# A change to a kernel

A Trainium2 kernel in Tile. Each change is traced through the code before it is run; then its result is given, and at the end why.

## The inputs

From the reference program:

~~~python
D_MODEL = 4096
BATCH = 1
SEQ = 256
DEPTH = 1
MIX_WIDTH = D_MODEL
ML_HEADS = 8
ML_DV = MIX_WIDTH // 2 // ML_HEADS
ML_DQK = ML_DV // 2
ML_WIDTH = ML_HEADS * ML_DV
ML_QK_WIDTH = ML_HEADS * ML_DQK
ML_CHUNK = 64
ML_CONV = 4
NSA_HEADS = 16
NSA_HD = (MIX_WIDTH - ML_WIDTH) // NSA_HEADS
NSA_GROUPS = 4
NSA_HPG = NSA_HEADS // NSA_GROUPS
NSA_WIDTH = NSA_HEADS * NSA_HD
NSA_KV_WIDTH = NSA_GROUPS * NSA_HD
CMP_STRIDE = 16
CMP_LEN = 2 * CMP_STRIDE
CMP_HIDDEN = 2 * NSA_HD
SEL_LEN = 64
SEL_TOPK = 16
SEL_QBLOCK = 64
WIN = 512
WIN_QBLOCK = 128
N_BRANCH = 3
REL_BUCKETS = 32
REL_MAX_DIST = 128
PLE_DIM = 256
EPS = 1e-6
NEG_INF = -1e30
FORCE_SCORE = 1e4
IN_SPLITS = (ML_QK_WIDTH, ML_QK_WIDTH, ML_WIDTH, ML_WIDTH, ML_WIDTH, ML_HEADS, ML_HEADS,
             NSA_WIDTH, NSA_KV_WIDTH, NSA_KV_WIDTH, NSA_KV_WIDTH, NSA_KV_WIDTH,
             NSA_KV_WIDTH, NSA_KV_WIDTH, NSA_HEADS * N_BRANCH, NSA_WIDTH)
IN_WIDTH = sum(IN_SPLITS)
_drawn_inputs = setup_inputs
def setup_inputs(seed: int = 0) -> dict:
    key = jax.random.key(seed)
    ks = jax.random.split(key, 20)
    L = DEPTH
    def nrm(k, shape, s):
        return s * jax.random.normal(k, shape, jnp.float32)
    return {
        'x': nrm(ks[0], (BATCH, SEQ, D_MODEL), 1.0),
        'p': nrm(ks[1], (DEPTH, BATCH, SEQ, PLE_DIM), 1.0),
        'norm_w': 1.0 + nrm(ks[2], (L, D_MODEL), 0.05),
        'w_in': nrm(ks[3], (L, D_MODEL, IN_WIDTH), D_MODEL ** -0.5),
        'ml_conv_w': nrm(ks[4], (L, ML_CONV, 2 * ML_QK_WIDTH), ML_CONV ** -0.5),
        'ml_i_bias': nrm(ks[5], (L, ML_HEADS), 0.1),
        'ml_f_bias': 3.0 + nrm(ks[6], (L, ML_HEADS), 0.5),
        'ml_head_norm_w': 1.0 + nrm(ks[7], (L, ML_HEADS, ML_DV), 0.05),
        'nsa_q_norm_w': 1.0 + nrm(ks[8], (L, NSA_HD), 0.05),
        'nsa_k_norm_w': 1.0 + nrm(ks[9], (L, N_BRANCH, NSA_HD), 0.05),
        'cmp_pe_k': nrm(ks[10], (L, CMP_LEN, NSA_HD), 0.1),
        'cmp_pe_v': nrm(ks[11], (L, CMP_LEN, NSA_HD), 0.1),
        'cmp_k_w1': nrm(ks[12], (L, CMP_LEN * NSA_HD, CMP_HIDDEN), (CMP_LEN * NSA_HD) ** -0.5),
        'cmp_k_w2': nrm(ks[13], (L, CMP_HIDDEN, NSA_HD), CMP_HIDDEN ** -0.5),
        'cmp_v_w1': nrm(ks[14], (L, CMP_LEN * NSA_HD, CMP_HIDDEN), (CMP_LEN * NSA_HD) ** -0.5),
        'cmp_v_w2': nrm(ks[15], (L, CMP_HIDDEN, NSA_HD), CMP_HIDDEN ** -0.5),
        'rel_bias': nrm(ks[16], (REL_BUCKETS, NSA_HEADS), 0.5),
        'w_out': nrm(ks[17], (L, MIX_WIDTH, D_MODEL), MIX_WIDTH ** -0.5),
        'ple_proj': nrm(ks[18], (L, PLE_DIM, D_MODEL), PLE_DIM ** -0.5),
        'ple_gate': nrm(ks[19], (L, D_MODEL, D_MODEL), D_MODEL ** -0.5),
    }
def setup_inputs(seed=0):
    import zlib
    import numpy as np
    out = dict(_drawn_inputs(seed))
    spreads = {}
    factors = {'ml_i_bias': 64.0,
     'ml_head_norm_w': 5.669,
     'nsa_q_norm_w': 8.0,
     'nsa_k_norm_w': 8.0,
     'cmp_pe_k': 8.0,
     'cmp_pe_v': 5.381,
     'rel_bias': 6.063}
    for name, (base, spread) in spreads.items():
        noise = np.random.default_rng([zlib.crc32(name.encode()), seed]).standard_normal(out[name].shape)
        drawn = base * np.exp(spread * noise) if base else spread * noise
        out[name] = __import__('jax').numpy.asarray(drawn.astype(out[name].dtype))
    for name, factor in factors.items():
        out[name] = (out[name] * factor).astype(out[name].dtype)
    return out
~~~

## The kernel

This version passes the check below. Parts that the changes do not touch are left out, as marked.

~~~python
from collections import deque
from contextlib import ExitStack
import numpy as np
import concourse.bass as bass
import concourse.tile as tile
from concourse import mybir
from concourse._compat import with_exitstack
from concourse.masks import make_identity
F32 = mybir.dt.float32
F32R = mybir.dt.float32r
AF = mybir.ActivationFunctionType
OP = mybir.AluOpType
AX = mybir.AxisListType
S = 256
D = 4096
EPS = 1e-6
NEG = -1e30
NCMP = 15
HD = 128
COLS = {"kc": 10256, "vc": 10768, "ks": 11280, "vs": 11792, "kw": 12304, "vw": 12816}
COLS.update({f"nq{i}": 8208 + 512 * i for i in range(4)})
COLS.update({f"mq{i}": 512 * i for i in range(2)})
COLS.update({f"mk{i}": 1024 + 512 * i for i in range(2)})
COLS.update({f"mv{i}": 2048 + 512 * i for i in range(4)})
GATES = [("nz", 0), ("nz", 1), ("mz", 0), ("mo", 0), ("mz", 1), ("mo", 1)]
GATE0 = {"nz": 13376, "mz": 6144, "mo": 4096}
EARLY = {-9: ("vs", "vw"), -8: ("mv0", "mv1"), -7: ("ks", "kw"), -10: ("nq1", "nq0")}
ORDER = ["kc", "vc", "small", -9, -8, -7, -10, "nq2", "nq3", "mq0", "mk0", "mq1", "mk1", "mv2", "mv3"]
WIDE = [n for n in ORDER if n != "small" and n not in EARLY]
LOOK = 3
XN = (16, 19, 22, 25)
RAWB = 6
HALVES = slice(0, 256), slice(256, 512)
def cols(m, j):
    return m[:, :, 256 * j:256 * j + 256]
def stream(m, j, c=slice(0, 512)):
    return m[:, :, 256 * j + c.start // 2:256 * j + c.stop // 2].rearrange("p h b -> p b h")
MIXED = (3, 5, 7, 9, 11, 13)
LATE = (7, 9, 11)
MORE = 1
def _plan(head, mixed, between, tail):
    p = [("C", k) for k in head]
    for m, k in zip(mixed, between):
        ms = m if isinstance(m, tuple) else (m,)
        p += [("a", x) for x in ms] + [("C", k)] + [("c", x) for x in ms]
    return p + [("C", k) for k in tail]
PROJ = [("p", 0), ("p", 1)]
FULL = _plan((0,), (3, 5, 7, (9, 11), 13, 1), (2, 4, 6, 8, 10, 12), (14, 15))
SIX = _plan((0, 1), MIXED, (2, 4, 6, 8, 10, 12), (14, 15))
TWICE = (3, (5, 7), 9, 11, (13, 1))
SHIFT = _plan((0,), TWICE, (2, 4, 6, 8, 10), (12, 14, 15))
PLANS = {g: FULL for g in (-5, -4, -3, -2, 1, 2)}
PLANS[-9] = PLANS[-7] = SIX
PLANS[-8] = _plan((0, 1, 2, 3, 4, 5), (7, 9, 11, 13), (6, 8, 10, 12), (14, 15))
CMP_AT = range(2, 12, 3)
PLANS[-10] = _plan((0, 1, 2, 3, 4, 5, 6), (7, 9, (11, 13)), (8, 10, 12), (14, 15))
PLANS[-6] = PLANS[-8]
PLANS[-1] = PLANS[3] = SHIFT
PLANS[0] = _plan((0, 1, 2, 3, 4, 5, 6, 7), (9, 11, 13), (8, 10, 12), (14, 15))
PLANS[4] = PLANS[0][:8] + PROJ + PLANS[0][8:]
PLANS.update({g: _plan((0,), (), (), ()) + PROJ + _plan((2,), TWICE, (4, 6, 8, 10, 12), (14, 15)) for g in (5, 6)})
PLANS[7] = _plan((0,), (), (), ()) + PROJ + _plan((1,), MIXED, (2, 4, 6, 8, 10, 12), (14, 15))
class Acc:
    def __init__(self, n):
        self.n, self.i, self.t = n, 0, None
@with_exitstack
def hymba_block(ctx: ExitStack, tc: tile.TileContext, a, out: bass.AP):
    nc = tc.nc
    MM = nc.tensor.matmul
    cp = ctx.enter_context(tc.tile_pool(name="consts", bufs=1))
    sm_ = ctx.enter_context(tc.tile_pool(name="smalls", bufs=1))
    wk = ctx.enter_context(tc.tile_pool(name="work", bufs=1))
    psp = ctx.enter_context(tc.tile_pool(name="psum", bufs=1, space=bass.MemoryType.PSUM))
    drp = ctx.enter_context(tc.tile_pool(name="dram", bufs=1, space=bass.MemoryType.DRAM))
    ctx.enter_context(tc.manual_schedule())
    def bank(bset, i, shape):
        if bset:
            return side(i, shape)
        return psp.tile(shape, F32, tag=f"mm{i // 2}", name=f"mm{i // 2}", bufs=2)
    def side(i, shape):
        return psp.tile(shape, F32, tag=f"sd{i}", name=f"sd{i}")
    def utile(shape):
        return wk.tile(shape, F32, tag="u", name="u", bufs=3)
    def sqtile(shape):
        return wk.tile(shape, F32, tag="sq", name="sq")
    def stile(shape):
        return wk.tile(shape, F32, tag="s", name="s", bufs=3)
    def pttile(shape):
        return wk.tile(shape, F32, tag="pt", name="pt", bufs=2)
    def small(shape, tag, bufs=2):
        return sm_.tile(shape, F32, tag=tag, name=tag, bufs=bufs)
    tables = deque()
    def const(name, shape):
        t = cp.tile(shape, F32, name=name + "_c")
        tables.append(lambda: nc.sync.dma_start(t, a[name]))
        return t
    pad = sm_.tile([128, 16], F32, name="pad")
    nw = cp.tile([128, 32], F32, name="nw")
# ... lines 99 to 102 left out
    oh = wk.tile([33, 912], F32R, tag="sq", name="oh")
# ... lines 104 to 106 left out
    nc.scalar.activation(pad[:, 0:1], warm[:, 1:2], AF.Copy)
    wps = side(3, [128, 512])
    for n in (512, 512, 128):
        MM(wps[:, 0:n], warm[:, 128:256], warm[:, 0:n], start=True, stop=True)
    idn = cp.tile([128, 128], F32, name="idn")
    make_identity(nc, idn)
    epst = cp.tile([128, 1], F32, name="epst")
# ... lines 114 to 123 left out
    w2 = wk.tile([128, 4, 128], F32, tag="w2", name="w2")
    tables.append(lambda: nc.sync.dma_start(w2, a["w2"]))
    rt = cp.tile([128, 2], F32, name="rt")
    cw = cp.tile([128, 3], F32, name="cw")
    biasc = cp.tile([128, 23, 16], F32, name="biasc")
    nc.gpsimd.memset(biasc[:, 15:23], NEG)
    gi = cp.tile([128, 2, 64], F32, name="gi")
    sg = cp.tile([128, 2, 48], F32, name="sg")
    kct = cp.tile([128, 4, 32], F32, name="kct")
    nc.gpsimd.memset(kct, 0.0)
    hmask = cp.tile([128, 4], F32, name="hmask")
# ... lines 135 to 137 left out
    mrow = cp.tile([8, 256], F32, name="mrow")
    gt = cp.tile([128, 3, 8], F32, name="gt")
    em = cp.tile([128, 2, 8], F32, name="em")
    hss = cp.tile([128, 2, 8], F32, name="hss")
    rr = cp.tile([128, 2, 8], F32, name="rr")
    mrow_d = drp.tile([8, 256], F32, name="mrow_d")
    rext_d = drp.tile([16, 384], F32, name="rext_d")
# ... lines 145 to 147 left out
    def step(queues=None):
        for queue in queues or (urgent, fifo, third):
            if queues is None and queue is fifo and fifo:
                step([third])
            while queue:
                try:
                    next(queue[0])
                    return True
                except StopIteration:
                    queue.popleft()
        return False
    def require(flag):
        n = 0
        while flag not in done:
            n += 1
            assert step() and n < 10000, flag
    def rsqrt(dst, src, n):
        nc.scalar.activation(dst, src, AF.Sqrt, scale=1.0 / n, bias=epst[0:dst.shape[0]])
        nc.vector.reciprocal(dst, dst)
    def scaled(dst, ps, t, eng):
        if eng:
            nc.scalar.activation(dst, ps, AF.Copy, scale=rt[:, t:t + 1])
        else:
            nc.vector.tensor_scalar(dst, ps, rt[:, t:t + 1], None, op0=OP.mult)
# ... lines 172 to 188 left out
    relr = oh[:, 864:896]
    p0 = side(0, [16, 384])
    p1 = side(1, [128, 15, 32])
    def split_rel():
        nc.vector.tensor_copy(relr[:, 0:16], rel33)
        nc.vector.tensor_sub(relr[:, 16:32], rel33, relr[:, 0:16])
    def bias_products():
        for i in range(2):
            MM(p0, relr[:, 16 * i:16 * i + 16], oh[:, 0:384], start=(i == 0), stop=(i == 1))
        for c in range(15):
            i0 = 384 + 128 - 16 * c - 31 + 255
            MM(p1[:, c, :], oh[:, i0:i0 + 128], relr, start=True, stop=True)
    def t_tables():
        rext = stile([16, 384])
        nc.vector.tensor_copy(rext, p0)
        nc.gpsimd.dma_start(rext_d, rext)
        nc.scalar.activation(biasc[:, 0:15], p1[:, :, 0:16], AF.Copy)
        nc.vector.tensor_add(biasc[:, 0:15], p1[:, :, 16:32], biasc[:, 0:15])
        yield
    def evac_u(ps, flag):
        u = utile([128, 2, 512])
        scaled(u[:, 0], ps[0], 0, True)
        scaled(u[:, 1], ps[1], 1, False)
        done.add(flag)
        return u
    def transposed(u, t):
        p = side(t, [128, 4, 128])
        for i in range(4):
            nc.tensor.transpose(p[:, i, :], u[:, t, i * 128:(i + 1) * 128], idn)
        return p
    held = {}
    def t_c(ps, flag, kv):
        u = evac_u(ps, flag)
        yield
        yield
        ct = wk.tile([128, 4, 256], F32, tag="qt", name="ct", bufs=2)
        held[f"c{kv}"] = ct
        pp = [transposed(u, 0), transposed(u, 1)]
        yield
        nc.scalar.activation(ct[:, :, 0:128], pp[0], AF.Copy)
        nc.vector.tensor_copy(ct[:, :, 128:256], pp[1])
        done.add(f"tc{kv}")
        yield
    xq = [None] * 4
    def t_xp():
        for q in range(4):
            if q % 2 == 0:
                held["xq"] = wk.tile([128, 2, 8, 120], F32, tag=f"nat{q // 2}", name="xq")
# ... lines 237 to 246 left out
    def t_move():
        for kp in (3, 5):
            new = mixed_tiles(kp)
            for to, t in zip(new, cb[kp]):
                nc.scalar.activation(to, t, AF.Copy)
                yield
            cb[kp] = new
        done.add("moved")
    def t_small_evac(ps, flag, st):
        nc.vector.tensor_copy(st, ps[0][:, 0:256])
        done.add(flag)
        yield
    def t_small(st):
        while "own-9" not in done:
            yield
        p = side(0, [128, 2, 64])
        for t in range(2):
            MM(p[:, t, :], st[:, t * 128:(t + 1) * 128], fold, start=True, stop=True)
        yield
        for t in range(2):
# ... lines 267 to 269 left out
        yield
        p = side(0, [8, 2, 256])
        for t in range(2):
            for k in range(2):
# ... lines 274 to 303 left out
        yield
        p = side(1, [128, 5, 8])
        for i, src in enumerate((li[:, 0:128], gx, li[:, 128:256], ft[:, 0:128], ft[:, 128:256])):
            nc.tensor.transpose(p[:, i, :], src, idn[0:8, 0:8])
# ... lines 308 to 325 left out
    def t_k(u, br):
        if br == 0:
            for i, n in enumerate(("kh", "kl")):
                held[n] = wk.tile([128, 4, 2, 256], F32R, tag=f"nat{i}", name=n)
        kh, kl = held["kh"], held["kl"]
        yield from normed(u)
        pp = [transposed(u, 0), transposed(u, 1)]
        yield
        c = cw[:, br + 1:br + 2]
        for t in range(2):
            r = slice(t * 128, (t + 1) * 128)
            nc.scalar.activation(kh[:, :, br, r], pp[t], AF.Copy, scale=c)
            nc.vector.scalar_tensor_tensor(kl[:, :, br, r], pp[t], c, kh[:, :, br, r], op0=OP.mult, op1=OP.subtract)
        done.add(f"k{br}")
        yield
    def t_cmp1(ps):
        hs = held["hs"] = pttile([128, 256])
        for kv in range(2):
            r = slice(64 * kv, 64 * kv + 60)
            nc.scalar.activation(hs[r], ps[r], AF.Silu)
        done.add("cmp1")
        yield
    def t_cmp2():
        hs = held["hs"]
        hp = wk.tile([128, 2, 4, 128], F32, tag="qt", name="hp", bufs=2)
        nc.gpsimd.memset(hp, 0.0)
        yield
        pp = [side(2, [128, 2, 60]), side(3, [128, 2, 60])]
        for kv in range(2):
            r = slice(64 * kv, 64 * kv + 60)
            for c in range(2):
                nc.tensor.transpose(pp[kv][:, c, :], hs[r, c * 128:(c + 1) * 128], idn[r, r])
        yield
        hk = stile([128, 2, 60])
        nc.vector.tensor_copy(hk, pp[0])
        for h in range(4):
            for c in range(2):
                nc.vector.tensor_copy(hp[:, c, :, 32 * h:32 * h + NCMP],
                                      pp[1][:, c, :].rearrange("p (g b) -> p g b", b=NCMP))
            if h % 2:
                yield
        pk = side(2, [60, 128])
        pv = side(3, [128, 4, 128])
        for c in range(2):
            MM(pk, hk[:, c, :], w2[:, c, :], start=(c == 0), stop=(c == 1))
        for g in range(4):
            for c in range(2):
                MM(pv[:, g, :], hp[:, c, g, :], w2[:, 2 + c, :], start=(c == 0), stop=(c == 1))
        yield
        ss = small([128, 1], "ss1")
        kn = stile([60, 128])
        nc.scalar.activation(kn, pk, AF.Square, accum_out=ss[0:60])
        vh, vl = held["vcmp"] = [wk.tile([128, 4, 128], F32R, tag=tag, name=n)
# ... lines 379 to 384 left out
        nc.scalar.activation(kn, pk, AF.Copy, scale=ss[0:60, 0:1])
        yield
        p = side(3, [128, 60])
        nc.tensor.transpose(p, kn, idn[0:60, 0:60])
        yield
# ... lines 390 to 393 left out
    def t_evac(ps, flag):
        held[flag] = evac_u(ps, flag)
        unread.append(flag)
        yield
    def t_norm(flag, g):
        while g and f"bd{g - 1}" not in done:
            yield
        yield from normed(held[flag])
        done.add(f"n{flag}")
    def t_nq(flag, g):
        while f"n{flag}" not in done:
            yield
        u = held.pop(flag)
        pp = [transposed(u, 0), transposed(u, 1)]
        unread.remove(flag)
        yield
        qh, ql = (wk.tile([128, 4, 256], F32R, tag="qt", name=n, bufs=2) for n in ("qh", "ql"))
        qt = sqtile([128, 4, 256])
        for t in range(2):
            r = slice(t * 128, (t + 1) * 128)
            nc.scalar.activation(qh[:, :, r], pp[t], AF.Copy)
            nc.vector.tensor_sub(ql[:, :, r], pp[t], qh[:, :, r])
        yield
        nc.scalar.activation(qt[:, :, 0:128], pp[0], AF.Copy)
        nc.vector.tensor_copy(qt[:, :, 128:256], pp[1])
        tb = {}
        def load_tb(h):
            tb[h] = wk.tile([128, 256], F32, tag="tb", name="tb", bufs=4)
            nc.gpsimd.dma_start(tb[h], bass.AP(tensor=rext_d.tensor,
                                               offset=rext_d.offset + (4 * g + h) * 384 + 1,
                                               ap=[[1, 128], [1, 256]]))
# ... lines 425 to 427 left out
        while "cmp" not in done:
            yield
        pt_ = side(1, [128, 256])
        for h in range(4):
            MM(pt_[32 * h:32 * h + 32], kct[:, g, :], qt[:, h, :], start=True, stop=True)
        yield
        ct = stile([128, 256])
        nc.scalar.activation(ct, pt_, AF.Copy)
        yield
        pc = side(2, [128, 2, 4, 32])
        for t in range(2):
            nc.tensor.transpose(pc[:, t].rearrange("p h c -> p (h c)"), ct[:, t * 128:(t + 1) * 128], idn)
        bd = wk.tile([128, 2, 4, 128], F32R, tag="sq", name="bd")
# ... lines 441 to 448 left out
        nc.vector.tensor_reduce(m8, scv, axis=AX.X, op=OP.max)
        nc.vector.tensor_tensor(scv, scv, m8[:, :, None].to_broadcast([128, 8, NCMP]), op=OP.subtract)
        sg4 = sg.rearrange("p t (h b) -> p t h b", b=3)
        def cmp_exp():
            nc.scalar.activation(scv, scv, AF.Exp)
        def cmp_scale():
            sm = small([128, 8], "sm8")
            nc.vector.tensor_reduce(sm, scv, axis=AX.X, op=OP.add)
            nc.vector.reciprocal(sm, sm)
            nc.vector.tensor_tensor(sm.rearrange("p (t h) -> p t h", t=2), sm.rearrange("p (t h) -> p t h", t=2),
                                    sg4[:, :, 4 * g:4 * g + 4, 0], op=OP.mult)
            nc.vector.tensor_tensor(scv, scv, sm[:, :, None].to_broadcast([128, 8, NCMP]), op=OP.mult)
            for t in range(2):
                nc.vector.tensor_tensor(scv[:, 4 * t:4 * t + 4], scv[:, 4 * t:4 * t + 4],
                                        mask01[:, t, None, :].to_broadcast([128, 4, NCMP]), op=OP.mult)
            vh, vl = held["vcmp"]
            for h in range(4):
                nc.scalar.activation(bd[:, 0, h, :], vh[:, g, :], AF.Copy, scale=hmask[:, h:h + 1])
            nc.vector.tensor_tensor(bd[:, 1], vl[:, g, None, :].to_broadcast([128, 4, 128]),
                                    hmask[:, :, None].to_broadcast([128, 4, 128]), op=OP.mult)
        def cmp_trans(pp):
            for t in range(2):
                nc.tensor.transpose(pp[:, t, :], sc[:, 4 * t:4 * t + 4, :].rearrange("p h c -> p (h c)"), idn)
        def cmp_values(pct):
            for t in range(2):
                for i, j in ((0, 0), (1, 0), (0, 1)):
                    MM(o[t].rearrange("p h d -> p (h d)"), pct[:, i, t, :], bd[:, j].rearrange("p h d -> p (h d)"),
                       start=(i, j) == (0, 0), stop=False)
        o = [side(2, [128, 4, 128]), side(3, [128, 4, 128])]
        kh, kl, v = held["kh"], held["kl"], held["v"]
        units = [(h, t) for h in range(4) for t in range(2)]
        sb, mx, sums, ptb, psd = {}, {}, {}, {}, {}
        def scores(i):
            h, t = units[i]
            n = 128 * (t + 1)
            psd[i] = side(0, [128, n, 2])
            r = slice(t * 128, (t + 1) * 128)
            k2, kl2 = (m[:, g, :, 0:n].rearrange("p b s -> p s b") for m in (kh, kl))
            MM(psd[i], qh[:, h, r], k2, start=True, stop=False)
            MM(psd[i], ql[:, h, r], k2, start=False, stop=False)
            MM(psd[i], qh[:, h, r], kl2, start=False, stop=True)
            if t == 0 and h + 2 < 4:
                load_tb(h + 2)
        def bias_max(i):
            h, t = units[i]
            n = 128 * (t + 1)
            sb[i] = stile([128, 2, n])
            bias = tb[h][:, n - 1::-1] if n == 256 else tb[h][:, 127::-1]
            nc.vector.tensor_tensor(sb[i], psd[i].rearrange("p s b -> p b s"), bias[:, None, :].to_broadcast([128, 2, n]), op=OP.add)
            mx[i] = small([128, 2], "mx2", 3)
            nc.vector.tensor_reduce(mx[i], sb[i], axis=AX.X, op=OP.max, negate=True)
        def expo(i):
            sums[i] = small([128, 2], "sm2", 3)
            for b in range(2):
                nc.scalar.activation(sb[i][:, b], sb[i][:, b], AF.Exp, bias=mx[i][:, b:b + 1],
                                     accum_out=sums[i][:, b:b + 1])
        def coef(i):
            h, t = units[i]
            nc.vector.reciprocal(sums[i], sums[i])
            nc.vector.tensor_mul(sums[i], sums[i], sg4[:, t, 4 * g + h, 1:3])
        def scale(i):
            for b in range(2):
                nc.scalar.activation(sb[i][:, b], sb[i][:, b], AF.Copy, scale=sums[i][:, b:b + 1])
        def trans(i):
            h, t = units[i]
            if i:
                psd[i] = side(1, [128, 2, t + 1, 128])
            else:
                tp = side(1, [128, 4, 128])
                psd[0] = tp[:, 0:2].rearrange("p b (s q) -> p b s q", s=1)
                tp = tp[:, 2:4]
                cmp_trans(tp)
                psd["c"] = tp
            for b in range(2):
                for s in range(t + 1):
                    nc.tensor.transpose(psd[i][:, b, s, :], sb[i][:, b, s * 128:(s + 1) * 128], idn)
        def copy_pt(i):
            h, t = units[i]
            ptb[i] = pttile([128, 2, t + 1, 128])
            nc.vector.tensor_copy(ptb[i], psd[i])
        def pv(i):
            h, t = units[i]
            for b in range(2):
                for s in range(t + 1):
                    MM(o[t][:, h, :], ptb[i][:, b, s, :], v[:, s, b, g * 128:(g + 1) * 128],
                       start=False, stop=(i == 6 + t and b == 1 and s == t))
        def at(f, i):
            if 0 <= i < 8:
                f(i)
        for i in range(12):
            at(scores, i)
            if i == 4:
                cmp_values(pct)
            at(trans, i - 3)
            at(pv, i - 4)
            at(bias_max, i)
            if i == 0:
                cmp_exp()
            elif i == 1:
                cmp_scale()
            elif i == 3:
                pct = wk.tile([128, 2, 2, 128], F32R, tag="pt", name="pct", bufs=2)
                nc.scalar.activation(pct[:, 0], psd["c"], AF.Copy)
                nc.vector.tensor_sub(pct[:, 1], psd["c"], pct[:, 0])
            elif i == 4:
                done.add(f"bd{g}")
            at(copy_pt, i - 3)
            at(expo, i)
            if i < 8:
                behind.append(lambda i=i: (coef(i), scale(i)))
            yield
        if g % 2 == 0:
            nat[2 + g // 2] = wk.tile([128, 2, 1024], F32, tag=f"nat{2 + g // 2}", name=f"y{2 + g // 2}")
        y = nat[2 + g // 2]
        for t in range(2):
            nc.scalar.activation(y[:, t, (g % 2) * 512:(g % 2) * 512 + 512], o[t].rearrange("p h d -> p (h d)"), AF.Copy)
        done.add(f"nq{g}")
        yield
    def t_mqk(flag, k, j):
        u = held.pop(flag)
        pp = [transposed(u, 0), transposed(u, 1)]
        unread.remove(flag)
        c = utile([128, 4, 264])
        nc.gpsimd.memset(c[:, :, 0:3], 0.0)
        yield
        nc.scalar.activation(c[:, :, 3:131], pp[0], AF.Copy)
        nc.vector.tensor_copy(c[:, :, 131:259], pp[1])
        yield
        acc = sqtile([128, 4, 256])
# ... lines 578 to 584 left out
        r = wk.tile([128, 4, 256], F32, tag="qt", name="mqk", bufs=2)
# ... lines 586 to 588 left out
    def new_mv(i):
        mv = wk.tile([128, 2080], F32, tag="ab"[i], name="mv")
        held[f"mv{i}"] = mv[:, 0:2056].rearrange("p (t h d) -> p t h d", t=2, h=4)
        nc.gpsimd.memset(held[f"mv{i}"][:, :, :, 256:257], 1.0)
    def t_mv(ps, flag, j):
        if j == 2:
            new_mv(1)
        for t in range(2):
            scaled(held["mv1"][:, t, 2 * (j % 2):2 * (j % 2) + 2, 0:256],
                   ps[t].rearrange("p (h d) -> p h d", d=256), t, t == 0)
        done.add(flag)
        yield
    def t_mlstm(j):
# ... lines 602 to 605 left out
        def load_m(hl):
            mbs[hl] = wk.tile([128, 2, 128], F32, tag="tb", name="mb", bufs=4)
            nc.gpsimd.dma_start(mbs[hl], bass.AP(tensor=mrow_d.tensor, offset=mrow_d.offset + (4 * j + hl) * 256,
                                                 ap=[[0, 128], [1, 256]]))
        for hl in range(2):
            load_m(hl)
        y = nat[j] = wk.tile([128, 2, 1024], F32, tag=f"nat{j}", name=f"y{j}")
        yield
        st = [{} for _ in range(4)]
        def scores(hl):
            ps = st[hl]["ps"] = side(hl % 2, [128, 3, 128])
            MM(ps[:, 0:2, :].rearrange("p a b -> p (a b)"), k[:, hl, 0:128], q[:, hl, :], start=True, stop=True)
            MM(ps[:, 2, :], k[:, hl, 128:256], q[:, hl, 128:256], start=True, stop=True)
        def decay(hl):
            h, mb = 4 * j + hl, mbs.pop(hl)
            if hl + 2 < 4:
                load_m(hl + 2)
            w = st[hl]["w"] = stile([128, 3, 128])
            tm = st[hl]["tm"] = stile([128, 2, 128])
            nc.vector.tensor_tensor(tm, mb, future[:, None, :].to_broadcast([128, 2, 128]), op=OP.add)
            nc.scalar.activation(w[:, 1], mb[:, 1], AF.Exp, bias=gt[:, 1, h:h + 1], scale=-1.0)
        def decay2(hl):
            h, w, tm = 4 * j + hl, st[hl]["w"], st[hl]["tm"]
            nc.scalar.activation(w[:, 0], tm[:, 0], AF.Exp, bias=gt[:, 0, h:h + 1], scale=-1.0)
            nc.scalar.activation(w[:, 2], tm[:, 1], AF.Exp, bias=gt[:, 2, h:h + 1], scale=-1.0)
        def weigh(hl):
            sc = st[hl]["sc"] = pttile([128, 3, 128])
            nc.vector.scalar_tensor_tensor(sc, st[hl]["ps"], 128 ** -0.5, st[hl]["w"], op0=OP.mult, op1=OP.mult)
        def values(hl):
            sc = st[hl]["sc"]
            n = st[hl]["n"] = [side(2, [128, 257]), side(3, [128, 257])]
            MM(n[0], sc[:, 0], v[:, 0, hl, :], start=True, stop=True)
            MM(n[1], sc[:, 1], v[:, 0, hl, :], start=True, stop=False)
            MM(n[1], sc[:, 2], v[:, 1, hl, :], start=False, stop=True)
        def normal(hl):
            h, n = 4 * j + hl, st[hl]["n"]
# ... lines 642 to 666 left out
    def new_stat(c):
        sh[c] = wk.tile([128, 4, 256], F32R, tag=f"sh{c}", name=f"sh{c}")
        sl[c] = wk.tile([128, 4, 256], F32R, tag=f"sl{c}", name=f"sl{c}")
    cb = {}
    def mixed_tiles(kp, tag="b"):
        if tag == "e":
            if kp in (3, 7, 11):
                held["cb"] = wk.tile([128, 2, 2, 4, 128], F32R, tag={3: "a", 7: "nat2", 11: "nat3"}[kp], name="cb")
            t = held["cb"][:, int(kp in (5, 9, 13))]
            return t[:, 0], t[:, 1]
        if tag == "t":
            return [[wk.tile([128, 2, 128], F32R, tag="tb", name="cb", bufs=4) for _ in range(2)] for _ in range(2)]
        if kp == MORE:
            t = wk.tile([128, 2, 4, 128], F32R, tag="a" if tag == "b" else "b", name="cb")
        elif kp in (3, 5):
            t = wk.tile([128, 2, 4, 128], F32R, tag="qt", name="cb", bufs=2)
        elif kp == 7:
            t = wk.tile([128, 2, 4, 128], F32R, tag="sq", name="cb")
        elif kp == 13:
            return [wk.tile([128, 4, 128], F32R, tag="pt", name="cb", bufs=2) for _ in range(2)]
        else:
            if kp == 9:
                held["cb"] = wk.tile([128, 2, 2, 4, 128], F32R, tag=tag, name="cb")
            t = held["cb"][:, int(kp == 11)]
        return t[:, 0], t[:, 1]
    def runs(t, v):
        return [(t[i], v[:, 2 * i:2 * i + 2]) for i in range(2)] if isinstance(t, list) else [(t, v)]
# ... lines 694 to 714 left out
    def t_late():
        while "ml0" not in done:
            yield
        yield from t_mix(LATE[1:], "x", "a")
    def t_stat(chunks, weighted, bset=1, pace=2, pause=0):
        def chunk(c, col0, gate, flag):
            src, o = nat[col0 // 1024], col0 % 1024
            scales = col0 // 128 in weighted
            pp = [bank(bset, 2 * (c % 2) + half, [128, 2, 256]) for half in range(2)]
            for i in range(4):
                for t in range(2):
                    k = o + i * 128
                    nc.tensor.transpose(pp[i // 2][:, i % 2, t * 128:(t + 1) * 128], src[:, t, k:k + 128], idn)
            yield
            new_stat(c)
            f = {}
            for half in range(2):
                p, hs = pp[half], slice(2 * half, 2 * half + 2)
                w = [hnw[:, col0 // 128 + 2 * half + i:col0 // 128 + 2 * half + i + 1] for i in range(2)] if scales else None
                if 2 * c + half in MIXED or flag in (f"y{MORE // 2}", f"r{MORE // 2}") and half == MORE % 2:
# ... lines 735 to 749 left out
            for half in range(2):
                p, hs = pp[half], slice(2 * half, 2 * half + 2)
                if scales and half in f:
                    nc.vector.tensor_sub(sl[c][:, hs].rearrange("p k t -> p (k t)"),
                                         f[half].rearrange("p a t -> p (a t)"),
                                         sh[c][:, hs].rearrange("p k t -> p (k t)"))
                elif scales:
                    for i in range(2):
                        k = col0 // 128 + 2 * half + i
# ... lines 759 to 782 left out
        under_way, waiting = deque(), deque(chunks)
# ... lines 784 to 796 left out
    def gemm_unit(src, mm, pre=None, post=None, kind="wide"):
        units.append(dict(src=src, mm=mm, pre=pre, post=post, kind=kind))
    ngroup = [0]
    evq = []
    def wide_group(name, w, stat_flag, post, marks=None):
# ... lines 802 to 806 left out
        def start():
            if prev:
                require(prev)
            box["ps"] = [psp.tile([128, 512], F32, tag=tag or f"mm{t}", name=tag or f"mm{t}", bufs=2) for t in range(2)]
        for u in range(16):
            def mm(hi, lo, u=u):
                for j in range(2):
                    c, k = divmod(2 * u + j, 4)
                    first, last = (u == 0 and j == 0), (u == 15 and j == 1)
                    for s, m, st in ((sh, hi, first), (sl, hi, False)):
                        for t in range(2):
                            MM(box["ps"][t], s[c][:, k, t * 128:(t + 1) * 128], stream(m, j), start=st, stop=False)
                    for t in range(2):
                        MM(box["ps"][t], sh[c][:, k, t * 128:(t + 1) * 128], stream(lo, j), start=False, stop=last)
            def pre(u=u):
                if u == 0:
                    start()
                if stat_flag and u % 2 == 0:
                    require(f"{stat_flag}{u // 2}")
            def fin(u=u):
                if marks and u % 2:
                    done.add(f"{marks}{u // 2}")
                if u == 15:
                    post(box["ps"], flag)
            gemm_unit(w[u], mm, pre, fin)
    def add(*gens):
        fifo.extend(gens)
    xraw = {}
    def split_x(k):
        c, kk = divmod(k, 4)
        if kk == 0:
            new_stat(c)
        x = xraw[c][:, kk]
        nc.scalar.activation(sh[c][:, kk], x, AF.Copy, scale=nw[:, k:k + 1])
        nc.vector.scalar_tensor_tensor(sl[c][:, kk], x, nw[:, k:k + 1], sh[c][:, kk],
                                       op0=OP.mult, op1=OP.subtract)
    def evac(ps, flag):
        while len(unread) > 1:
            assert step()
        urgent.append(t_evac(ps, flag))
    def p1_post(name):
        kind, i = name[:2], name[2:]
        i = int(i) if i.isdigit() else 0
        def post(ps, flag):
            if name == "kc":
                add(t_c(ps, flag, 0))
                urgent.append(t_mix((3, 5), "e", "e"))
            elif name == "vc":
                add(t_c(ps, flag, 1), t_xp())
            elif kind == "nq":
                evac(ps, flag)
                third.append(t_norm(flag, i))
                add(t_nq(flag, i))
            elif kind in ("mq", "mk"):
                evac(ps, flag)
                add(t_mqk(flag, int(kind == "mk"), i))
                if name == "mk0":
                    add(t_mlstm(0))
                if name == "mk1":
                    third.append(t_late())
                    add(t_mix(LATE[:1], "x"), t_mlstm(1))
            elif kind == "mv":
                if i == 2:
                    require("nq3")
# ... lines 871 to 874 left out
    def small_group():
        flag = "ev_small"
        box = {}
        def post():
            st = pttile([128, 256])
            urgent.append(t_small_evac(box["ps"], flag, st))
            add(t_small(st), t_move())
        prev = evq[-2]
        evq.append(flag)
        def pre():
            require(prev)
            box["ps"] = [psp.tile([128, 512], F32, tag=f"mm{t}", name=f"mm{t}", bufs=2) for t in range(2)]
        for u in range(4):
            def mm(hi, lo, u=u):
                for j in range(8):
                    c, k = divmod(8 * u + j, 4)
                    MM(box["ps"][0][:, 0:256], hi[:, j], sh[c][:, k], start=(u == 0 and j == 0), stop=False)
                    MM(box["ps"][0][:, 0:256], hi[:, j], sl[c][:, k], start=False, stop=(u == 3 and j == 7))
            gemm_unit(a["w_small"][u], mm, pre if u == 0 else None,
                      post if u == 3 else None, kind="narrow")
    cbox = {}
    def cmp_unit(u):
        def pre():
            if u == 0:
                require("own-9")
                cbox["ps"] = side(3, [128, 256])
            if u % 4 == 0:
                require(f"xq{u // 4}")
        def mm(raw, _):
            o = cbox["ps"]
            for j in range(2):
                l = 2 * u + j
                for kv in range(2):
                    MM(o[64 * kv:64 * kv + 60], xq[l // 8][:, l % 8, 60 * kv:60 * kv + 60],
                       raw[:, j, 256 * kv:256 * kv + 256], start=(l == 0), stop=(l == 31))
        gemm_unit(a["w1"][u], mm, pre, (lambda: urgent.append(t_cmp1(cbox["ps"]))) if u == 15 else None, kind="raw")
    def t_p():
        pr = utile([128, 2, 256])
        nc.sync.dma_start(pr, a["p"])
        yield
        ph, pl = (wk.tile([128, 2, 256], F32R, tag=tag, name=n) for n, tag in (("ph", "w2"), ("pl", "vcmp")))
        nc.scalar.activation(ph, pr, AF.Copy)
        nc.vector.tensor_sub(pl, pr, ph)
        held["ph"], held["pl"] = ph, pl
        done.add("p")
        yield
    def load_x(g, t):
        if t == 0:
            nat[g] = wk.tile([128, 2, 1024], F32, tag=f"nat{g}", name=f"x1_{g}")
        nc.sync.dma_start(nat[g][:, t], a["x"][t * 128:(t + 1) * 128, g * 1024:(g + 1) * 1024])
# ... lines 925 to 942 left out
    def t_x1_own(g, own):
        while f"mix{g}" not in done:
            yield
        for j in range(2):
            for t in range(2):
                c = nat[g][:, t, 512 - 512 * j:1024 - 512 * j]
                nc.vector.tensor_add(c, own[t][j].t, c)
        done.add(f"own{g}")
        yield
# ... lines 952 to 1024 left out
    def t_early_own(g, own, us):
# ... lines 1026 to 1032 left out
        if g == -9:
            held["v"] = wk.tile([128, 2, 2, 512], F32, tag="b", name="vsw")
        elif g == -8:
            new_mv(0)
        for j in range(2):
            for t in range(2):
                if g == -9:
                    scaled(held["v"][:, t, 1 - j], us[j][:, t], t, t == 0)
                elif g == -8:
                    scaled(held["mv0"][:, t, 2 - 2 * j:4 - 2 * j, 0:256],
                           us[j][:, t].rearrange("p (h d) -> p h d", d=256), t, t == 0)
# ... lines 1044 to 1046 left out
        if g == -7:
            add(t_k(us[1], 0), t_k(us[0], 1))
            third.append(t_cmp2())
        elif g == -10:
            for i in range(2):
                flag = f"ev_nq{i}"
# ... lines 1053 to 1056 left out
    def emit(seq):
        for acc, s, m in seq:
            MM(acc.t, s, m, start=acc.i == 0, stop=acc.i == acc.n - 1)
            acc.i += 1
    def pair_group(g, w, stat):
        plan = PLANS[g]
        bset = g % 2
        nC, nM = (sum(1 for kind, _ in plan if kind == x) for x in "Ca")
        own = [[Acc(6 * nC + (0 if (t, j) == (1, 0) else 3 * nM)) for j in range(2)] for t in range(2)]
        oth = [Acc(3 * nM) for _ in range(4)]
        us, pj, raw, left, tail = [], {}, {}, {c: 2 for c in range(8)}, []
        def start():
            if g == -9:
                require("tc1")
            elif g == -10:
                require("oth-7")
            elif g == -6:
                require("ev_mv2")
                require("ev_mv3")
# ... lines 1076 to 1081 left out
        def start_oth():
            for flag in {-9: ("ev_kc", "ev_vc", "ev_small"), -8: ("own-9", "small", "cmp1"), -7: ("own-8", "moved"), -10: ("own-7", "k1", "cmp"),
                         -6: ("ml1",)}.get(g, (f"own{g - 1}",)):
                require(flag)
            require(f"{stat}7")
            if g >= 4:
                require(f"pj{g}")
            for i in range(4):
                oth[i].t = bank(1 - bset, i, [128, 512])
        def blocks(kp):
            c, b = kp // 2, 2 * (kp % 2)
            return lambda k, t: (sh[c][:, b + k, t * 128:(t + 1) * 128], sl[c][:, b + k, t * 128:(t + 1) * 128])
        def product(acc, st, hi, lo):
            return [(acc, st[0], hi), (acc, st[1], hi), (acc, st[0], lo)]
        def both(*products):
            emit([p for ps in zip(*products) for p in ps])
        def mixed(kp, i):
            return [t[i // 2][:, i % 2] if isinstance(t, list) else t[:, i] for t in cb[kp]]
        def new_activations(g, chunks, b):
            if g < 0:
                add(t_stat([(c, (c * 512 + 2048) % 4096, f"p1_{c}", f"y{c}") for c in chunks], range(16), b, 1 + b, 2 - 2 * b))
            else:
                add(t_stat([(c, c * 512, f"p2_{c}", f"r{c}") for c in chunks], (), b, 1 + b, 2 - 2 * b))
        def finish(kp):
            if g in (-1, 3):
                left[kp // 2] -= 1
                if not left[kp // 2]:
                    done.add(f"p{1 + (g == 3)}_{kp // 2}")
        first, first_a = [True], [True]
        def unit(src, split, mm, kp=None, opens=False, post=None):
            def pre():
                if first[0]:
                    start()
                    first[0] = False
                if kp is not None:
                    require(f"{stat}{kp // 2}" + ("m" if opens else ""))
                if opens and first_a[0]:
                    start_oth()
                    first_a[0] = False
            units.append(dict(src=src, mm=mm, pre=pre, post=post, kind="pair", split=split))
        def sums(kp, k):
            r0, r = raw[kp]
            if k == 0:
                nc.vector.tensor_add(cols(r0, 1), cols(r0, 1), cols(r0, 0))
            elif k == 1:
                nc.vector.tensor_add(cols(r0, 0), cols(r0, 0), cols(r, 0))
            else:
                nc.vector.tensor_add(cols(r, 0), cols(r, 0), cols(r0, 1))
                nc.vector.tensor_add(cols(r, 1), cols(r, 1), cols(r, 0))
        opened = deque()
        def split_and_sum(r, kp=None):
            low = split_all(r)
            def rest():
                hl = low()
                if opened and opened[0][0] != kp:
                    sums(*opened.popleft())
                return hl
            return rest
# ... lines 1140 to 1161 left out
            def post():
                if k:
                    finish(kp)
            unit(w[kp, k], split, mm, kp, post=post)
        def a_units(kp):
            def split1(r):
                raw[kp] = [r]
                return split_one(r)
            def split2(r):
                raw[kp].append(r)
                low = split_all(r, keep=True)
                def rest():
                    hl = low()
                    sums(kp, 0)
                    opened.extend(((kp, 1), (kp, 2)))
                    return hl
                return rest
            def mm1(hi, lo):
                emit(product(oth[0], blocks(kp)(0, 0), stream(hi, 0), stream(lo, 0)))
            def mm2(hi, lo):
                both(product(own[0][0], mixed(kp, 2), stream(hi, 0), stream(lo, 0)),
                     product(own[0][1], blocks(kp)(1, 0), stream(hi, 1), stream(lo, 1)))
# ... lines 1184 to 1186 left out
            def mm1(hi, lo):
                both(product(oth[3], mixed(kp, 1), stream(hi, 0), stream(lo, 0)),
                     product(oth[1], mixed(kp, 3), stream(hi, 1), stream(lo, 1)))
            def mm2(hi, lo):
                both(product(oth[2], mixed(kp, 0), stream(hi, 0), stream(lo, 0)),
                     product(own[1][1], blocks(kp)(1, 1), stream(hi, 1), stream(lo, 1)))
            def post():
                finish(kp)
                if last:
                    urgent.append(t_x1_oth(g, oth) if 0 <= g < 4 else t_out_oth(g, oth, us))
                    if g in (-1, 3):
                        new_activations(g, range(2), 0)
            unit(None, lambda _: split_and_sum(raw[kp][0], kp), mm1)
            unit(None, lambda _: split_and_sum(raw[kp][1], kp), mm2, post=post)
        def p_unit(j):
            box = {}
            def pre():
                require("p")
                require(f"own{g - 1}")
                if g == 4:
                    require("r7")
                box["ps"] = [bank(1 - bset, 2 * j + t, [128, 512]) for t in range(2)]
            def mm(hi, lo):
                ps, ph, pl = box["ps"], held["ph"], held["pl"]
                for t in range(2):
                    tk = slice(t * 128, (t + 1) * 128)
                    for k in range(2):
                        MM(ps[t], ph[:, k, tk], stream(hi, k), start=(k == 0), stop=False)
                        MM(ps[t], pl[:, k, tk], stream(hi, k), start=False, stop=False)
                        MM(ps[t], ph[:, k, tk], stream(lo, k), start=False, stop=(k == 1))
            def t_pj():
                if j == 0:
                    pj[0] = wk.tile([128, 2, 2, 512], F32, tag="a", name="pj")
                for t in range(2):
                    nc.scalar.activation(pj[0][:, j, t], box["ps"][t], AF.Copy)
                if j == 1:
                    done.add(f"pj{g}")
                yield
# ... lines 1225 to 1243 left out
                def late(t=t, after=after):
                    if after:
                        after()
                    require("y5" if g == 0 else "y7")
                    load_x(g, t)
# ... lines 1249 to 1272 left out
        elif name in EARLY:
# ... lines 1274 to 1287 left out
    def load(n):
# ... lines 1289 to 1293 left out
        raws[n] = wk.tile([128, 8, 64] if units[n]["kind"] == "narrow" else [128, 2, 512], F32, tag="raw", name="raw", bufs=RAWB)
# ... lines 1295 to 1299 left out
        if n in XN:
            j = XN.index(n)
            nat[j] = wk.tile([128, 2, 1024], F32, tag=f"nat{j}", name=f"xn{j}")
# ... lines 1303 to 1306 left out
    def split_tiles():
        return (wk.tile([128, 2, 512], F32R, tag="whi", name="whi", bufs=LOOK + 1),
                wk.tile([128, 2, 512], F32R, tag="wlo", name="wlo", bufs=LOOK + 1))
    def split_all(r, keep=False):
        hi, lo = split_tiles()
        nc.scalar.activation(hi, r, AF.Copy)
        def low():
            nc.vector.tensor_sub(lo, r, hi)
            held_raw[0] -= not keep
            return hi, lo
        return low
    def split_one(r):
        hi, lo = split_tiles()
        nc.scalar.activation(cols(hi, 0), cols(r, 1), AF.Copy)
        def low():
            nc.vector.tensor_sub(cols(lo, 0), cols(r, 1), cols(hi, 0))
            return hi, lo
        return low
    lows = {}
    def split_high(n):
# ... lines 1327 to 1332 left out
        elif kind == "narrow":
            hl = wk.tile([128, 8, 128], F32R, tag="whi", name="whl", bufs=LOOK + 1)
            nc.scalar.activation(hl[:, :, 0:64], r, AF.Copy)
            def low():
                nc.vector.tensor_sub(hl[:, :, 64:128], r, hl[:, :, 0:64])
                held_raw[0] -= 1
                return hl, None
# ... lines 1340 to 1363 left out
    N = len(units)
    loads = deque(n for n in range(N) if units[n]["src"] is not None)
    def load_some():
        while loads and held_raw[0] < RAWB:
            held_raw[0] += 1
            load(loads.popleft())
# ... lines 1370 to 1401 left out
def _bucket(dist):
    n = np.maximum(dist, 0)
    nf = np.maximum(n, 1).astype(np.float32)
    large = 16 + (np.log(nf / np.float32(16)) / np.float32(np.log(8.0)) * np.float32(16)).astype(np.int32)
    return np.where(n < 16, n, np.minimum(large, 31))
def _onehot():
    d = np.concatenate([np.arange(384) - 128, np.arange(480) - 255])
    o = np.zeros((33, d.size), np.float32)
    o[np.where(d < 0, 32, _bucket(d)), np.arange(d.size)] = 1.0
    return o
def _blocks(w, cols):
    k = w.shape[0]
    o = np.empty((len(cols), k // 256, 128, 2, 512), w.dtype)
    for g, c in enumerate(cols):
        b = w[:, c:c + 512]
        o[g] = b.reshape(k // 256, 2, 128, 256, 2).transpose(0, 2, 4, 1, 3).reshape(k // 256, 128, 2, 512)
    return o
def _pairs(w):
    v = w.reshape(16, 2, 128, -1, 2, 256, 2)[:, :, :, :, ::-1].transpose(3, 0, 1, 2, 6, 4, 5)
    return np.ascontiguousarray(v).reshape(-1, 16, 2, 128, 2, 512)
# ... lines 1422 to 1459 left out
def kernel(**inputs):
    import concourse.bacc as _bacc
    from concourse.bass_utils import run_bass_kernel_spmd as _run
    arrays = _layout({n: np.asarray(v) for n, v in inputs.items()})
    nc = _bacc.Bacc("TRN2", target_bir_lowering=False, num_devices=1, dynamic_dma_scratch_size=4096)
    args = {n: nc.dram_tensor(f"in_{n}", v.shape, mybir.dt.from_np(v.dtype), kind="ExternalInput").ap()
            for n, v in arrays.items()}
    out = nc.dram_tensor("out_x", (S, D), F32, kind="ExternalOutput").ap()
    with tile.TileContext(nc) as tc:
        hymba_block(tc, args, out)
    r = _run(nc, [{f"in_{n}": v for n, v in arrays.items()}], core_ids=[0])
    return r.results[0]["out_x"].reshape(1, S, D)
~~~

## The check

Each version is built for the chip and then run in the instruction-level simulator with its race detector on. The run must end, and the outputs must be finite and agree with the reference within bounds. A version can fail by a data race, a semaphore race, a deadlock, NaN or inf, wrong values, a read of memory that it has not written, or a refusal by the build. The simulator fills memory that was never written with NaN and refuses most reads of bytes that still belong to an earlier tile. Tile gives a tile its slot at its first write; tiles of one tag take their slots in the order in which the code first writes them, while other ready work may be reordered; a deadlock over slots is found when the kernel is built.

## Change 1, to the kernel above

~~~diff
--- before.py
+++ after.py
@@ -53,7 +53,7 @@
 PLANS[-9] = PLANS[-7] = SIX
 PLANS[-8] = _plan((0, 1, 2, 3, 4, 5), (7, 9, 11, 13), (6, 8, 10, 12), (14, 15))
 CMP_AT = range(2, 12, 3)
-PLANS[-10] = _plan((0, 1, 2, 3, 4, 5, 6), (7, 9, (11, 13)), (8, 10, 12), (14, 15))
+PLANS[-10] = _plan((0, 1, 2, 3, 4, 5, 6, 8), (7, 9, (11, 13)), (10, 12, 14), (15,))
 PLANS[-6] = PLANS[-8]
 PLANS[-1] = PLANS[3] = SHIFT
 PLANS[0] = _plan((0, 1, 2, 3, 4, 5, 6, 7), (9, 11, 13), (8, 10, 12), (14, 15))
@@ -461,18 +461,20 @@
             for t in range(2):
                 nc.vector.tensor_tensor(scv[:, 4 * t:4 * t + 4], scv[:, 4 * t:4 * t + 4],
                                         mask01[:, t, None, :].to_broadcast([128, 4, NCMP]), op=OP.mult)
+        def cmp_spread():
             vh, vl = held["vcmp"]
             for h in range(4):
                 nc.scalar.activation(bd[:, 0, h, :], vh[:, g, :], AF.Copy, scale=hmask[:, h:h + 1])
             nc.vector.tensor_tensor(bd[:, 1], vl[:, g, None, :].to_broadcast([128, 4, 128]),
                                     hmask[:, :, None].to_broadcast([128, 4, 128]), op=OP.mult)
-        def cmp_trans(pp):
+        def cmp_trans():
+            pp = psd["c"] = side(1, [128, 2, 128])
             for t in range(2):
                 nc.tensor.transpose(pp[:, t, :], sc[:, 4 * t:4 * t + 4, :].rearrange("p h c -> p (h c)"), idn)
         def cmp_values(pct):
             for t in range(2):
                 for i, j in ((0, 0), (1, 0), (0, 1)):
-                    MM(o[t].rearrange("p h d -> p (h d)"), pct[:, i, t, :], bd[:, j].rearrange("p h d -> p (h d)"),
+                    MM(o[t].rearrange("p h d -> p (h d)"), pct[i][:, t, :], bd[:, j].rearrange("p h d -> p (h d)"),
                        start=(i, j) == (0, 0), stop=False)
         o = [side(2, [128, 4, 128]), side(3, [128, 4, 128])]
         kh, kl, v = held["kh"], held["kl"], held["v"]
@@ -511,14 +513,7 @@
                 nc.scalar.activation(sb[i][:, b], sb[i][:, b], AF.Copy, scale=sums[i][:, b:b + 1])
         def trans(i):
             h, t = units[i]
-            if i:
-                psd[i] = side(1, [128, 2, t + 1, 128])
-            else:
-                tp = side(1, [128, 4, 128])
-                psd[0] = tp[:, 0:2].rearrange("p b (s q) -> p b s q", s=1)
-                tp = tp[:, 2:4]
-                cmp_trans(tp)
-                psd["c"] = tp
+            psd[i] = side(1, [128, 2, t + 1, 128])
             for b in range(2):
                 for s in range(t + 1):
                     nc.tensor.transpose(psd[i][:, b, s, :], sb[i][:, b, s * 128:(s + 1) * 128], idn)
@@ -537,7 +532,9 @@
                 f(i)
         for i in range(12):
             at(scores, i)
-            if i == 4:
+            if i == 2:
+                cmp_trans()
+            elif i == 4:
                 cmp_values(pct)
             at(trans, i - 3)
             at(pv, i - 4)
@@ -546,10 +543,11 @@
                 cmp_exp()
             elif i == 1:
                 cmp_scale()
-            elif i == 3:
-                pct = wk.tile([128, 2, 2, 128], F32R, tag="pt", name="pct", bufs=2)
-                nc.scalar.activation(pct[:, 0], psd["c"], AF.Copy)
-                nc.vector.tensor_sub(pct[:, 1], psd["c"], pct[:, 0])
+            elif i == 2:
+                pct = [wk.tile([128, 2, 128], F32R, tag="tb", name="pct", bufs=4) for _ in range(2)]
+                nc.scalar.activation(pct[0], psd["c"], AF.Copy)
+                nc.vector.tensor_sub(pct[1], psd["c"], pct[0])
+                cmp_spread()
             elif i == 4:
                 done.add(f"bd{g}")
             at(copy_pt, i - 3)
~~~

### Trace

1. Hunks in order.
 - `PLANS[-10]`: block 8 joins the head, the between list becomes `(10, 12, 14)` and the tail `(15,)`. It touches unit order and the counts nC and nM.
 - `cmp_spread` is split off from `cmp_scale`. It writes `bd` (tag `sq`) and reads `held["vcmp"]` and `hmask`.
 - `cmp_trans` takes its own PSUM tile `side(1, [128, 2, 128])`, tag `sd1`, stored as `psd["c"]`.
 - `cmp_values` indexes `pct[i][:, t, :]`, a list of two tiles.
 - `trans(i)` always takes a fresh `side(1, ...)`; unit 0 no longer shares its tile with the compressed transposes.
 - In the loop, `cmp_trans()` runs at i == 2. `pct` becomes two `[128, 2, 128]` F32R tiles of tag `tb`, bufs=4, written at i == 2 instead of one tile of tag `pt` at i == 3. `cmp_spread()` follows.

2. The plan. Old: C blocks are 0-6 (7), 8, 10, 12 (3) and 14, 15 (2), so nC = 12; mixed are 7, 9, 11, 13, so nM = 4. New: head 0-6 and 8 (8), between 10, 12, 14 (3), tail 15 (1), again nC = 12 and nM = 4. Is any of the 16 blocks lost or doubled? C gives 0,1,2,3,4,5,6,8,10,12,14,15 and the mixed ones give 7,9,11,13. Each appears once, so `Acc(6 * nC + ...)` and `Acc(3 * nM)` keep their counts. `finish` acts only for g in (-1, 3). The hunk only moves `start_oth` one C block later. The bodies of `c_unit` and some of `a_units` are left out; the printed counts stand.

3. `cmp_spread` and `bd`. `bd` is read first in `cmp_values`, at i == 4, and `cmp_spread` writes both halves at i == 2. `held["vcmp"]` is set in `t_cmp2`, and `while "cmp" not in done: yield` precedes this code; the line adding that flag is left out, but the read only moves later. Nothing else printed reads `bd` in between. The `bd{g}` flag is still set at i == 4, after `cmp_values`.

4. `cmp_trans` data. The transposes read `sc`, which `cmp_exp` (i == 0) and `cmp_scale` (i == 1) finish in `scv`. At i == 2 they come after these writers in the code, and Tile adds the waits. The size is 2*128*4 = 1024 bytes per partition, within one 2 KiB bank. `pct[0]` is a ScalarE read of PSUM and `pct[1]` a VectorE `tensor_sub` with one PSUM input (`psd["c"]`) and one SBUF input (`pct[0]`). The Trainium skill's PSUM page allows at most one tensor input from PSUM for a VectorE instruction, so that is legal. Both outputs are F32R in SBUF, as the old ones were. In `cmp_values`, `pct[i][:, t, :]` is [128, 128], the same shape as the old `pct[:, i, t, :]`.

5. Slots of tag `tb`, bufs=4. Users in this generator: `load_tb(h)` for four heads, and now two `pct` tiles. `scores(i)` contains `if t == 0 and h + 2 < 4: load_tb(h + 2)`.
 - Before the loop: lines 425 to 427 are left out, but `bias_max(0)` reads `tb[0]` and `bias_max(2)` reads `tb[1]`, while `scores` loads only heads 2 and 3. So `tb[0]` and `tb[1]` must both have been created before i == 2's `bias_max`, and hence before `pct`.
 - i == 0: `scores(0)` is (h=0, t=0) and loads `tb[2]`.
 - i == 1: `scores(1)` is (0, 1), no load; `bias_max(1)` is the last reader of `tb[0]`.
 - i == 2: `scores(2)` is (1, 0) and loads `tb[3]`. `bias_max(2)` reads `tb[1]`. Then `pct[0]` and `pct[1]` are first written.
 So six tiles of one tag are first written by the end of i == 2, the two `pct` being fifth and sixth.

6. Which of the four earlier ones can be released by then? `tb[0]` is finished after `bias_max(1)`, so `pct[0]` takes that slot. `tb[1]` has a reader left: unit 3 is (h=1, t=1), so `bias_max(3)` at i == 3 reads it. `tb[2]` is read by `bias_max(4)` and `bias_max(5)`; `tb[3]` by `bias_max(6)` and `bias_max(7)`. Thus `pct[1]` needs a slot that can come, at the earliest, from `tb[1]` after `bias_max(3)`. Other `tb` users (`load_m`, `mixed_tiles` with "t") could only occupy more slots.

7. Can `bias_max(3)` be carried out before `pct[1]`? In code order it is later on the same engine: the `tensor_sub` into `pct[1]` is VectorE at i == 2, and `bias_max(3)` is a VectorE `tensor_tensor` at i == 3. The Trainium skill says the VectorE queue is strict FIFO, so with code order kept the engine blocks at once. The question remains whether reordering ready work could rescue it. `bias_max(3)` first writes `sb[3] = stile([128, 2, n])`, tag `s`, bufs=3. `sb[0]`, `sb[1]` and `sb[2]` are the three preceding tiles of that tag in this loop, and their last readers are the transposes `trans(0)` at i == 3, `trans(1)` at i == 4 and `trans(2)` at i == 5. So `sb[3]` needs `trans(0)` first.

8. Can `trans(0)` go ahead without `pct[1]`? It now writes a fresh `psd[i] = side(1, [128, 2, t + 1, 128])`. `side` names the tag `sd1` without `bufs`, and the pool has `bufs=1`, so one slot exists. Its previous holder is `psd["c"]`, whose last reader is `nc.vector.tensor_sub(pct[1], psd["c"], pct[0])`. Hence `trans(0)` waits for that `tensor_sub`.

 The loop closes:
 - `pct[1]`'s write waits for the slot of `tb[1]`, which waits for `bias_max(3)`;
 - `bias_max(3)` waits for a slot of `s`, which waits for `trans(0)` reading `sb[0]`;
 - `trans(0)` waits for `sd1`, which waits for the read of `psd["c"]` in `pct[1]`'s write.

 Reordering ready work does not break it, since every edge is a slot or a data dependency.

9. Does the old code have the same cycle? There `pct` was one tile of tag `pt`, bufs=2. `tb` then held exactly its four tiles per group with no fifth inside the loop, and unit 0's transposes and the compressed ones shared one `sd1` tile. None of these edges was present.

10. Remaining places. Space: a `pct` tile is 1024 bytes per partition, as is a `tb` tile of [128, 256] F32, so the tag does not grow. `sd1` is padded to a bank either way. The `pt` tag loses a user, which frees `copy_pt` a little. The o[t] accumulation still starts in `cmp_values` at i == 4, before `at(pv, i - 4)` in that pass, so `start` comes first on those columns. No fault there.

11. Weighing. The plan edit, the split of `cmp_spread` and the operand shapes hold. The fault is the `tb` tag: it is met at i == 2 in the first `t_nq` group that enters the loop, whatever the order of other work, and Tile finds a deadlock over slots when the kernel is built. No data race or wrong value can come earlier, as nothing runs. The forecast is a deadlock.

Verdict before the run: it deadlocks (chance of passing: 4 in 100).

### Result

The version deadlocked.

~~~text
DeadlockException: Deadlock detected!
Tile raw_4310 (needed by I-4311, InstDMACopy from kernel.py::1297) is waiting for a slot of tag 'raw' (without tag= or offset=, a tile's tag is its name) of pool 'work' (bufs=6); all of that tag's slots are held by raw_4110, raw_4133, raw_4153, raw_4177, raw_4220, raw_4260.
Tile sd1_4333 (needed by I-4334, InstMatmult from kernel.py::519) is waiting for a slot of tag 'sd1' (without tag= or offset=, a tile's tag is its name) of pool 'psum' (bufs=1); all of that tag's slots are held by sd1_4286.
Tile pct_4294 (needed by I-4296, InstTensorTensor from kernel.py::549) is waiting for a slot of tag 'tb' of pool 'work' (bufs=4); all of that tag's slots are held by pct_4293, tb_4107, tb_4205, tb_4284.
If the tiles on a line above must be live at the same time, raise bufs= for their tag or give some of them another tag.
  line 1466, in kernel: with tile.TileContext(nc) as tc:
~~~

## Trying a fix

Steps 6 to 8 found it: pct_4294 (I-4296, line 549) is `pct[1]`; pct_4293 took `tb[0]`'s slot, tb_4107, tb_4205 and tb_4284 are heads 1 to 3; sd1_4333's waiting matmult at line 519 is `trans(0)`, sd1_4286 is `psd["c"]`.

~~~diff
--- before.py
+++ after.py
@@ -490,6 +490,6 @@
             MM(psd[i], ql[:, h, r], k2, start=False, stop=False)
             MM(psd[i], qh[:, h, r], kl2, start=False, stop=True)
-            if t == 0 and h + 2 < 4:
-                load_tb(h + 2)
+            if i in (0, 4):
+                load_tb(2 + i // 4)
         def bias_max(i):
             h, t = units[i]
~~~

Head 3 now loads at i == 4. At i == 2 only heads 1 and 2 hold `tb` slots, so both `pct` tiles fit; head 3 takes the slot freed by `bias_max(3)`, ahead of its first reader `bias_max(6)`. No space is added. The later load could wait on the Pool queue, and left-out lines or the new plan could hide a second fault, but no printed edge closes a new cycle. Chance of passing: 87 in 100.

The patched version passed the check.

The run confirms that loading head 3 at `scores(4)` removes the deadlock; the patched version was not run on a chip. The patch cures the fault and keeps both `pct` tiles in `tb`. Head 3's load now comes two passes later in the code. The pass does not prove the `PLANS[-10]` hunk or the split of `cmp_spread` alone.

## Why change 1 failed

The deciding rule is Tile's: a slot is released only after its tile's last use. The slot counts are in the code. In the passing kernel `pct` was one tile of tag `pt`, so within `t_nq` the tag `tb` served the four heads alone, and `psd["c"]` shared its `sd1` tile with unit 0. The message's `raw` line is likely a consequence.

On a chip. The build stops while the instructions are being ordered, so no program exists and nothing reaches a chip.

The trace in hindsight. The forecast before the first run was right. Steps 5 to 8 decided it. Step 2 is too narrow where it says that the hunk "only moves `start_oth` one C block later": the mixed blocks' `a` and `c` units of that plan move one C block later with it, which has no part in the fault. Step 9 is false where it says "None of these edges was present": the `s` edge already stood in the passing kernel, because `stile` had bufs=3 and `sb[3]` waited there too for `trans(0)`; the `tb` edge and the `sd1` edge were new. Step 5 inferred the loads of heads 0 and 1, which are in left-out lines, from their readers; the message agrees with it. The message lists no wait on tag `s`, so that link comes from the code. The patched version passed with both `pct` tiles still in `tb`, which agrees with the count.

To carry over. When a new tile is given an existing tag, count that tag's tiles written up to its first write and ask which are already finished with; if too few are, follow the last use of the next one through every slot it needs, single-slot PSUM tags included.
